# A change to a kernel

A Trainium2 kernel in raw Bass. Each change is traced through the code before it is run; then its result is given, and at the end why.

## The inputs

From the reference program:

~~~python
D_MODEL = 1024
BATCH = 1
SEQ = 512
DEPTH = 1
NSA_HEADS = 8
NSA_KV_GROUPS = 2
NSA_HPG = NSA_HEADS // NSA_KV_GROUPS
NSA_HEAD_DIM = 64
N_NSA_BRANCH = 3
CMP_LEN = 32
CMP_STRIDE = 16
CMP_HIDDEN = 128
SLC_LEN = 64
SLC_TOPK = 16
WINDOW = 512
Q_BLOCK = 128
FORCE_SCORE = 1.0e4
GLA_HEADS = 4
GLA_DK = 64
GLA_DV = 128
GLA_GATE_RANK = 16
GLA_GATE_TAU = 16.0
GLA_CHUNK = 64
ROPE_THETA = 500000.0
ROPE_DIM = NSA_HEAD_DIM // 4
D_FF = (8 * D_MODEL + 3 * 256 - 1) // (3 * 256) * 256
EPS = 1e-6
NEG_INF = -1e30
NSA_Q_COLS = NSA_HEADS * NSA_HEAD_DIM
NSA_KV_COLS = N_NSA_BRANCH * 2 * NSA_KV_GROUPS * NSA_HEAD_DIM
NSA_GATE_COLS = NSA_HEADS * N_NSA_BRANCH
GLA_QK_COLS = GLA_HEADS * GLA_DK
GLA_V_COLS = GLA_HEADS * GLA_DV
MERGE_COLS = 2 * D_MODEL
IN_COLS = NSA_Q_COLS + NSA_KV_COLS + NSA_GATE_COLS + 2 * GLA_QK_COLS + 2 * GLA_V_COLS + GLA_GATE_RANK + MERGE_COLS
DEPTH_2 = 4
N_MIXERS = 3
N_MLA_LAYERS = (DEPTH_2 + 2) // 3
N_SWA_LAYERS = (DEPTH_2 + 1) // 3
def setup_inputs(seed=0):
    out = dict(first_inputs(seed))
    for name, value in second_inputs(seed + 1).items():
        if name != "x":
            out[name + "_2"] = value
    return out
def setup_inputs(seed=0):
    import zlib
    import numpy as np
    out = dict(_drawn_inputs(seed))
    spreads = {}
    factors = {'norm_mix': 3.541,
     'cmp_pe_k': 8.0,
     'cmp_pe_v': 3.364,
     'gla_gate_b': 3.56,
     'gla_norm': 7.549,
     'norm_ffn': 4.023,
     'norm_final': 2.828,
     'mla_q_norm_2': 8.0,
     'mla_kv_norm_2': 8.0,
     'swa_sinks_2': 8.0}
    for name, (base, spread) in spreads.items():
        noise = np.random.default_rng([zlib.crc32(name.encode()), seed]).standard_normal(out[name].shape)
        drawn = base * np.exp(spread * noise) if base else spread * noise
        out[name] = jnp.asarray(drawn.astype(out[name].dtype))
    for name, factor in factors.items():
        out[name] = (out[name] * factor).astype(out[name].dtype)
    return out
~~~

## The kernel

This version passes the check below. Parts that the changes do not touch are left out, as marked.

~~~python
import numpy as np
import concourse.bass as bass
from concourse import mybir
from contextlib import ExitStack
F = mybir.dt.float32
R = mybir.dt.float32r
B16 = mybir.dt.bfloat16
I32 = mybir.dt.int32
ALU = mybir.AluOpType
ACT = mybir.ActivationFunctionType
AX = mybir.AxisListType
mult, add, sub = ALU.mult, ALU.add, ALU.subtract
T = 512
D = 1024
NT = 4
RAW_SLOTS = 3
W_SLOTS = 5
AHEAD = 3
PIECE = 1024
# ... lines 20 to 22 left out
ALL = slice(None)
LEVELS = (256, 128, 64, 32, 16, 8, 4, 2, 1)
HALVES = (slice(0, 512), slice(512, D))
TURNS = (((0, 0),), ((1, 0),), ((0, 1), (0, 3)), ((1, 1), (1, 3)), ((0, 2), (1, 2)))
PLACE = (0, 512, 1024, 896)
# ... lines 28 to 33 stand in the diff
def half(h):
    return slice(64 * (h % 2), 64 * (h % 2) + 64)
def pair(p, *ix):
    return [t[ix] for t in p]
def by_rows(w):
    return w.rearrange("(a p) n -> p a n", p=128)
def cut(src, n):
    k, per = src.shape[1], max(1, PIECE // n)
    return [(src[:, j:min(j + per, k), :], min(per, k - j)) for j in range(0, k, per)]
# ... lines 43 to 48 left out
    def next(self, *key):
        self.n += self.by
        if key and not self.counted:
            self.values[key] = self.n
        return (self.sem, self.by)
    def now(self):
        return (self.sem, self.n)
    def at(self, *key):
        return (self.sem, self.values[key] if self.counted else self.values.get(key, 0))
class Engine:
    def __init__(self, raw):
        self.raw, self.seen = raw, {}
    def wait_ge(self, *events):
        for sem, value in events:
            if value > self.seen.get(sem.name, 0):
                self.raw.wait_ge(sem, value)
                self.seen[sem.name] = value
def paced_steps(n, jobs, slots, score, value, after=lambda p: [], gates=False):
# ... lines 67 to 70 left out
        for kind, x in these:
# ... lines 72 to 106 left out
def program(nc, A, out):
    top = ExitStack()
    with top:
        names = {}
        def signal(name, by=1):
            return Signal(top.enter_context(nc.semaphore(name)), by)
        def alloc(cm, name, shape, dt=F, side="left"):
            names[name] = names.get(name, 0) + 1
            return cm.enter_context(nc.sbuf_tensor(f"{name}_{names[name]}", shape, dt, side=side))
        XT = (alloc(top, "XTh", [128, 8, T], R), alloc(top, "XTl", [128, 8, T], R))
        Wh = [alloc(top, "Wh", [128, PIECE], R) for i in range(W_SLOTS)]
        Wl = [alloc(top, "Wl", [128, PIECE], R) for i in range(W_SLOTS)]
        X = alloc(top, "X", [128, NT, D], side="right")
        Wr = [alloc(top, "Wr", [128, PIECE], side="right") for i in range(RAW_SLOTS)]
# ... lines 121 to 123 left out
        PS = [top.enter_context(nc.psum_tensor(f"PS{i}", [128, 512], F)) for i in range(8)]
        IDN = CST[:, C_ID:C_ID + 128]
        x_in = A["x"].rearrange("o (i p) d -> p (o i) d", p=128)
        def attention(cm, depth=2):
            return [alloc(cm, "P", [128, 2, 1280]) for _ in range(depth)], alloc(cm, "PT", [128, 2, 1280]), alloc(cm, "sm", [128, 24])
        def splits(cm, name, shape, **k):
            return [alloc(cm, name + "hl"[i], shape, R, **k) for i in range(2)]
# ... lines 131 to 134 left out
        with ExitStack() as cm:
            OB, OA = splits(cm, "OB", [128, 4, T]), splits(cm, "OA", [128, 4, T])
            with ExitStack() as c1:
# ... lines 138 to 141 left out
                KC, VC = alloc(c1, "KC", [128, 32]), alloc(c1, "VC", [32, 2, 64])
# ... lines 143 to 170 left out
            with ExitStack() as c1:
                MT = splits(c1, "MT", [128, 8, T])
                MG = [alloc(c1, "sg", [128, T]) for _ in range(2)]
                H1 = alloc(c1, "H", [128, 2, D])
        GV = [X[:, i // 2, HALVES[i % 2]] for i in range(NT)]
        GR = [X[:, 2 + i // 2, HALVES[i % 2]] for i in range(NT)]
        GE = [GB[:, 0, c] for c in HALVES]
        ON = GB[:, 1, :]
        def GA(f):
            return X[:, f % 4, :].rearrange("p (h d c) -> p d h c", h=2, d=2)[:, f // 4]
        def GF(f):
            return NB[f][:, :] if f < 7 else GB[:, 1, 0:T]
# ... lines 183 to 192 stand in the diff
            m_QT, m_KT = alloc(cm, "QT", [128, T]), alloc(cm, "KT", [128, T])
            QRT, KRT = alloc(cm, "QRT", [128, 8, T]), alloc(cm, "KRT", [128, T])
            m_V = alloc(cm, "V", [128, NT, D])
            with ExitStack() as c1:
                QN, KN = alloc(c1, "QN", [128, 384]), alloc(c1, "KN", [128, 256])
# ... lines 198 to 204 left out
        with ExitStack() as cm:
            s_QT, s_KT = alloc(cm, "QT", [128, 8, T]), alloc(cm, "KT", [128, 4, T])
            s_V, s_GT = alloc(cm, "V", [128, NT, 256]), alloc(cm, "GT", [128, 8, T])
            SB = [alloc(cm, "SB", [128, 2, T]) for _ in range(2)]
# ... lines 209 to 222 left out
        before = {"mix": "n0", "ffn": "mix", "mla0": "ffn", "swa": "mla0", "fox": "swa", "mla1": "fox"}
# ... lines 224 to 251 left out
        cst_in = signal("cst_in", 16)
        x_loaded, x_again = ([signal(f"{n}{i}", 16) for i in range(NT)] for n in ("x_loaded", "x_again"))
        gain_in = [signal(f"gain_in{j}", 16) for j in range(2)]
        raw_in = [signal(f"raw_in{i}", 16) for i in range(RAW_SLOTS)]
        weight_hi, weight_lo = signal("weight_hi"), signal("weight_lo")
        weight_used = signal("weight_used")
        psum_full = signal("psum_full")
        scores_full, turned_full, values_full = signal("scores_full"), signal("turned_full"), signal("values_full")
        by_act, by_dve = signal("by_act"), signal("by_dve")
# ... lines 261 to 273 stand in the diff
            e = Engine(raw)
            pe = raw
            idle, tenants = list(range(6)), {b: [] for b in range(8)}
            count = [0]
            def take(key):
                b = idle.pop(0)
                bank[key] = PS[b]
                return b
            def done(signal, *key):
                if not signal.counted:
                    due[signal, key] = min(count[0] + AHEAD + (key[:2] == ("swa", 1)), len(used) + W_SLOTS)
                return signal.next(*key)
            def give(b, *events, at=8):
                tenants[b] = events
# ... lines 288 to 298 stand in the diff
                return [t[0:p, a * n + c0:a * n + c1] for t in (Wh[i % W_SLOTS], Wl[i % W_SLOTS])]
            def mm3(o, l, r, start, stop):
                pe.matmul(o, l[0], r[1], start=start, stop=False)
                pe.matmul(o, l[1], r[0], start=False, stop=False)
                return pe.matmul(o, l[0], r[0], start=False, stop=stop)
            def columns(src):
                srcs = src if isinstance(src, list) else [(src, 0)]
                n = max(x[1] + x[0].shape[2] for x in srcs)
                return weight(srcs, n), n, srcs[0][0].shape[1]
            def proj_T(key, src, rhs, ready, *readers):
                i, n, kts = columns(src)
                b = take(key)
                e.wait_ge(weight_lo.at(i), *free(b), *ready)
                for a in range(kts):
                    ins = mm3(PS[b][0:n, :], part(i, a, n), pair(rhs, ALL, a, ALL), a == 0, a == kts - 1)
                ins.then_inc(*done(psum_full, *key))
                used[i] = psum_full.now()
                give(b, *readers)
            def first_T(s, products):
                ws = [(columns(src), take(key)) for key, src, _ in products]
                for h in range(2):
                    c = slice(256 * h, 256 * h + 256)
                    for f, (((i, n, kts), b), (key, _, _)) in enumerate(zip(ws, products)):
                        if h == 0 and f in (1, len(ws) - 1):
                            turn_tile(before[s], 2 if f == 1 else 3)
                        e.wait_ge(weight_lo.at(i), *free(b), normed(before[s], 2 * h + 1))
                        for a in range(kts):
                            ins = mm3(PS[b][0:n, c], part(i, a, n), pair(XT, ALL, a, c), a == 0, a == kts - 1)
                        if h:
                            ins.then_inc(*done(psum_full, *key))
# ... lines 329 to 331 left out
            def first_N(s, key, src, n, reader):
                bs = [take((*key, t)) for t in range(NT)]
# ... lines 334 to 337 left out
                for h in range(2):
                    for f, (i, a1, k) in enumerate(ws):
                        if h == 0 and f in (1, len(ws) - 1):
                            turn_tile(before[s], 2 if f == 1 else 3)
                        for t in (2 * h, 2 * h + 1):
                            e.wait_ge(weight_lo.at(i), *free(bs[t]), normed(before[s], t))
                            for a in range(k):
                                ins = mm3(PS[bs[t]][:, 0:n], pair(XT, ALL, a1 + a, tile(t)), part(i, a, n), a1 + a == 0, a1 + a == a0 - 1)
                            if a1 + k == a0:
                                ins.then_inc(*done(psum_full, *key, t))
                                if t == 3:
                                    used[i] = psum_full.now()
                            elif t == 3:
                                ins.then_inc(*weight_used.next())
# ... lines 352 to 366 left out
            def proj_N(key, parts, n, lhs, ready, reader):
                bs = [take((*key, t)) for t in range(NT)]
# ... lines 369 to 379 left out
            def turn_tile(s, i):
                H = rms.get(s)
                src = X[:, i, :] if H is None else H[:, i % 2, :]
# ... lines 383 to 387 left out
            def outproj(s, src, lhs, ready, norm=True, turned=True):
                bs = [[take(("y", s, i, c)) for c in range(2)] for i in range(NT)]
                kts = src.shape[1]
                tail = (4 if turned else 5) if norm else 1
                for a in range(kts - tail):
                    w = weight([(src[:, a:a + 1, :], 0)], D)
                    for i in range(NT):
                        for c in range(2):
                            e.wait_ge(weight_lo.at(w), *free(bs[i][c]), *ready(a))
                            ins = mm3(PS[bs[i][c]][:, :], pair(lhs, ALL, a, tile(i)), part(w, 0, D, 512 * c, 512 * c + 512), a == 0, False)
                    ins.then_inc(*weight_used.next())
                    used[w] = weight_used.now()
                ws = [(weight([(src[:, a:a + 1, :], 0)], D), a) for a in range(kts - tail, kts)]
                for i in range(NT):
                    if i == 0 and tail == 5:
                        for c in range(2):
                            for w, a in ws[:4]:
                                e.wait_ge(weight_lo.at(w), *free(bs[i][c]), *ready(a))
                                mm3(PS[bs[i][c]][:, :], pair(lhs, ALL, a, tile(i)), part(w, 0, D, 512 * c, 512 * c + 512), a == 0, False)
                    for c in range(2):
                        for w, a in ws[4:] if i == 0 and tail == 5 else ws:
                            e.wait_ge(weight_lo.at(w), *free(bs[i][c]), *ready(a))
                            ins = mm3(PS[bs[i][c]][:, :], pair(lhs, ALL, a, tile(i)), part(w, 0, D, 512 * c, 512 * c + 512), a == 0, a == kts - 1)
                            if i == NT - 1 and c == 1 and a < kts - 1:
                                ins.then_inc(*weight_used.next())
                                used[w] = weight_used.now()
                        ins.then_inc(*done(psum_full, "y", s, i, c))
                        give(bs[i][c], (by_dve, ("y" if s in ("ffn0", "ffn1", *rms) else "normed", s, i, c)))
                    if norm and turned and i in (1, 2):
                        turn_tile(s, i - 1)
                used[ws[-1][0]] = psum_full.at("y", s, NT - 1, 1)
            def scores(s, p, products, ready):
                bs = {(u, i): take(("score", s, p, u, i)) for i in (1, 2, 3) for u in range(2)}
# ... lines 421 to 434 left out
            def turn(s, p, Ps):
                P = Ps[p % len(Ps)]
# ... lines 437 to 467 left out
            bs = [take(("gr", t)) for t in range(NT)]
# ... lines 469 to 587 left out
            for kind, x in gla_steps:
                if kind == "job":
                    nsa_job(x)
                elif kind == "level":
                    dp, li = x
                    m = 0 if li == 0 else LEVELS[li - 1]
                    bs = [take(("gl", dp, li, hh)) for hh in range(2)]
# ... lines 595 to 616 left out
                elif kind == "sum":
                    dp = x
                    give_last()
                    bs = [take(("gs", dp, j)) for j in range(2)]
# ... lines 621 to 637 left out
                    sums = bs
# ... lines 639 to 645 left out
            P, PT, _ = n_att
            ob = [None]
            def c_turn(a):
                for u in range(2):
                    b = take(("c_turn", a, u))
                    e.wait_ge(by_dve.at("pc", a), *free(b))
                    transposes(b, [(PC[:, u, i, 0:31], 128 * i) for i in range(NT)], ("c_turn", a, u), psum_full)
                    give(b, (by_act, ("c_turn", a, u)))
            for kind, x in nsa_steps:
# ... lines 655 to 660 left out
                elif kind == "score":
                    if c == 0:
                        if a:
                            c_turn(a - 1)
                        bs = [take(("cmp", a, u)) for u in range(2)]
                        for i in range(NT):
                            for u, b in enumerate(bs):
                                e.wait_ge(*free(b), *ready)
                                ins = pe.matmul(PS[b][:, 32 * i:32 * i + 31], QR[half(u), a, tile(i)], KC[half(u), 0:31], start=True, stop=True)
                        ins.then_inc(*done(psum_full, "cmp", a))
# ... lines 671 to 677 left out
                elif kind == "value":
                    if c == 0:
                        ob[0] = take(("nsa_o", a))
                    e.wait_ge(*free(ob[0]))
# ... lines 682 to 685 left out
                    if c:
                        give(ob[0], (by_dve, ("nsa_o", a)))
            wa, wb = A["w_up_nsa"][0].rearrange("(u a p) n -> u p a n", u=2, p=64), by_rows(A["w_up_gla"][0])
            for f in range(8):
                proj_T(("ub", f), wb[:, :, tile(f)], OB, [by_dve.at("go", 1, 1)], (by_dve, ("ub", f)))
                proj_T(("ua", f), [(wa[u][:, :, tile(f)], 0, 64 * u) for u in range(2)], OA, [by_dve.at("nsa_o", 3)], (by_dve, ("ua", f)))
            outproj("mix", by_rows(A["w_out"][0]), MT, lambda a: [by_dve.at("mt", a)])
# ... lines 693 to 706 stand in the diff
                w = by_rows(A["mla_w_in_2"][li])
                P, PT, _ = m_att
                first_N(s, (s, "ca"), w[:, :, 0:336], 336, by_dve)
                proj_N((s, "cb"), cut(w[:, :, 336:672], 336), 336, XT, lambda t: [x_ready], by_dve)
                w_q = A["mla_w_q_up_2"][li].rearrange("(a p) (h c) -> p a h c", p=128, c=96)
                w_kv = A["mla_w_kv_up_2"][li].rearrange("(a p) (h c) -> p a h c", p=128, c=128)
# ... lines 713 to 725 left out
                for i in range(NT):
                    b = take((s, "ct", i))
                    e.wait_ge(by_dve.at(s, "cn", i), *free(b))
                    transposes(b, [(CN[:, i, tile(j)], 128 * j) for j in range(4)], (s, "ct", i), psum_full)
                    give(b, (by_dve, (s, "ck", i)))
                for key, c0, n, ready in (("ck1", 512, 128, "cn"), ("ckr", 672, 32, "kr")):
                    b = take((s, key))
                    e.wait_ge(by_dve.at(s, ready, 3) if ready == "cn" else by_dve.at(s, ready), *free(b))
# ... lines 734 to 739 left out
                for c in range(4):
                    b = take((s, "qt", c))
                    e.wait_ge(by_dve.at(s, "qn", 3), *free(b))
# ... lines 743 to 771 left out
            for kind, x in swa_steps:
# ... lines 773 to 781 left out
                elif kind == "score":
                    for t in range(2):
                        bs = [take(("score", s, x, u, t)) for u in range(2)]
# ... lines 785 to 803 left out
                elif kind == "value":
                    b = take((s, "o", x))
                    e.wait_ge(by_act.at("turned", s, x, 1, 0), by_dve.at("turned", s, x, 1, 1), *free(b), by_dve.at(s, "v", 3))
# ... lines 807 to 812 left out
                    ins.then_inc(*done(values_full, s, x))
# ... lines 814 to 817 left out
            P, PT, _ = f_att
# ... lines 819 to 831 left out
            for kind, x in fox_steps:
# ... lines 833 to 840 left out
                elif kind == "value":
                    b = take((s, "o", x))
                    e.wait_ge(by_dve.at(s, "v", x // 4, 3), *free(b))
# ... lines 844 to 847 left out
        def scalar(raw):
            e = Engine(raw)
            act = raw
            parts = [0]
            def weights(signal, *key):
                rounded(due[signal, key])
            def rounded(n):
# ... lines 855 to 864 stand in the diff
                e.wait_ge(signal.at(*key))
            def logs():
                act.preload_act_table_set("natural_log_exp_and_others")
            def gains(s, *rows):
                for j, r in enumerate(rows):
                    act.dma_start(GB[:, j, :], r.rearrange("(o n) -> o n", o=1).broadcast_to([128, D])).then_inc(*gain_in[j].next(s))
            def square(s, i, c, ready):
                H = H2 if s == "ffn" else rms[s]
# ... lines 873 to 877 left out
                act.activation(H[:, i % 2, HALVES[c]], X[:, i, HALVES[c]], ACT.Square, accum_out=ST[:, i, 4 + c:5 + c]).then_inc(
                    *by_act.next("square", s, i, c))
            def rsqrt(key, dst, q, v, scale=1.0):
# ... lines 881 to 883 left out
                act.activation(dst, q, ACT.Exp, scale=-0.5).then_inc(*by_act.next("rsqrt", *key))
            def turned_tile(s, i, wait=after):
                for c in range(2):
                    wait(psum_full, "xt", s, i, c)
                    ps = bank["xt", s, i, c][:, :].rearrange("p (j t) -> p j t", j=4)
                    act.copy(XT[0][:, 4 * c:4 * c + 4, tile(i)], ps).then_inc(*by_act.next("xt_hi", s, i, c))
            def new_stage(s):
                turned_tile(before[s], 3)
                e.wait_ge(normed(before[s], 3))
            def norm_tail(s):
                for i in range(NT):
# ... lines 895 to 904 left out
                    else:
                        e.wait_ge(by_dve.at("mean", s, i))
                        for c in range(2):
                            act.activation(X[:, i, HALVES[c]], bank["y", s, i, c][:, :], ACT.Square, bias=st[:, 2:3], accum_out=st[:, 4 + c:5 + c]).then_inc(
# ... lines 909 to 912 left out
            def high(dst, src, *key):
                act.copy(dst, src).then_inc(*by_act.next(*key))
            def exps(s, p, Ps, sm):
                P = Ps[p % len(Ps)]
# ... lines 917 to 925 left out
            def normalise(s, p, Ps, sm):
                P = Ps[p % len(Ps)]
# ... lines 928 to 1104 left out
            for f in range(8):
# ... lines 1106 to 1109 left out
                act.mul(MT[0][:, f, :], MG[f % 2][:, :], 0.5).then_inc(*by_act.next("mt_hi", f))
                if f >= 4:
                    act.dma_start(X[:, f - 4, :], x_in[:, f - 4, :]).then_inc(*x_again[f - 4].next("all"))
            logs()
            norm_tail("mix")
# ... lines 1115 to 1135 stand in the diff
                s = f"mla{li}"
                P, PT, sm = m_att
                n = 3 * li
                e.wait_ge(by_dve.at("normed", before[s], 3, 1))
                gains(s, A["ln_g_2"][n], A["ln_b_2"][n])
                new_stage(s)
                act.dma_start(QN[:, :], A["mla_q_norm_2"][li:li + 1, :].broadcast_to([128, 384])).then_inc(*norm_in[0].next(s))
                act.dma_start(KN[:, :], A["mla_kv_norm_2"][li:li + 1, :].broadcast_to([128, 256])).then_inc(*norm_in[1].next(s))
# ... lines 1144 to 1269 left out
        def vector(raw):
# ... lines 1271 to 1290 left out
            def rms_tile(s, i):
                st = ST[:, i, :]
                H = rms[s]
# ... lines 1294 to 1336 left out
            def residual(s, alpha, i, c, x_ready=None):
                cs = HALVES[c]
                e.wait_ge(psum_full.at("y", s, i, c), *([x_ready] if x_ready else []))
                y = bank["y", s, i, c][:, :]
                if alpha == ALPHA:
                    ve.scalar_tensor_tensor(y, X[:, i, cs], alpha, y, mult, add, accum_out=ST[:, i, c:c + 1]).then_inc(
                        *by_dve.next("y", s, i, c))
                else:
                    ve.scalar_tensor_tensor(X[:, i, cs], X[:, i, cs], alpha, y, mult, add).then_inc(*by_dve.next("y", s, i, c))
# ... lines 1346 to 1350 left out
                    (rms_tile if s in ("mix", "ffn") else layer_tile)(s, i)
                    if i == 3 and s != "mla1":
                        turned_tile(s, i - 1)
            def low(dst, src, hi, *key):
                ve.tensor_tensor(dst, src, hi.bitcast(F), sub).then_inc(*by_dve.next(*key))
            def copy(dst, src, *key):
                ve.tensor_copy(dst, src).then_inc(*by_dve.next(*key))
# ... lines 1358 to 1379 left out
            def normalise(s, p, Ps, sm, gate=None, between=lambda: None):
                P = Ps[p % len(Ps)]
# ... lines 1382 to 1386 left out
                    ve.tensor_tensor(r, r, gate, mult).then_inc(*by_dve.next("sums", s, p))
# ... lines 1388 to 1455 left out
            def nsa_job(name):
# ... lines 1457 to 1491 left out
                elif name == "co":
                    for j in range(2):
                        for g in range(2):
                            b = bank["co", j, g]
                            o, dst = ((b[64 * g:64 * g + 64, 0:31], KC[64 * g:64 * g + 64, 0:31]) if j == 0
# ... lines 1497 to 1503 left out
            def differences(dp, li):
                m = LEVELS[li]
                src = GC
                e.wait_ge(by_dve.now())
                if m >= 128:
                    src = S
# ... lines 1510 to 1588 left out
            for kind, x in nsa_steps:
# ... lines 1590 to 1593 left out
                elif kind == "score":
                    if c == 0:
# ... lines 1596 to 1598 left out
                        ve.tensor_tensor(p, p, unseen, add).then_inc(*by_dve.next())
                        e.wait_ge(by_dve.now())
                        ve.reduce_max(k[:, 0:8].rearrange("p (u i) -> p u i", u=2), p, AX.X, negate=True).then_inc(*by_dve.next())
                        e.wait_ge(by_dve.now())
                        ve.tensor_tensor(p, p, k[:, 0:8].rearrange("p (u i) -> p u i", u=2).unsqueeze(3).broadcast_to([128, 2, NT, 31]), add).then_inc(
                            *by_dve.next("pc_in", a))
                    else:
                        sums, r = (k[:, n:n + 8].rearrange("p (u i) -> p u i", u=2) for n in (8, 16))
                        e.wait_ge(by_act.at("pc", a))
                        ve.reduce_sum(sums, p, AX.X).then_inc(*by_dve.next())
# ... lines 1609 to 1614 left out
                        ve.tensor_tensor(p, p, r.unsqueeze(3).broadcast_to([128, 2, NT, 31]), mult).then_inc(*by_dve.next("pc", a))
# ... lines 1616 to 1624 left out
            for f in range(8):
# ... lines 1626 to 1628 left out
                ve.scalar_tensor_tensor(gb, gb, 1.0, bank["ub", f][:, :], add, mult).then_inc(*by_dve.next("ub", f))
                e.wait_ge(by_act.at("ga", f), psum_full.at("ua", f))
                ve.scalar_tensor_tensor(split(ga), GA(f), 1.0, split(bank["ua", f][:, :]), add, mult).then_inc(*by_dve.next("ua", f))
                e.wait_ge(by_dve.now())
                ve.tensor_tensor(ga, ga, gb, add).then_inc(*by_dve.next("merged", f))
                e.wait_ge(by_act.at("mt_hi", f), by_dve.now())
# ... lines 1635 to 1653 stand in the diff
                    e.wait_ge(psum_full.at(*key, i))
                    copy(dst(i), bank[(*key, i)][:, 0:n], *key, i)
            def mla(li):
                s = f"mla{li}"
                P, PT, sm = m_att
                turned_tile(before[s], 3)
                for k, c0 in (("ca", 0), ("cb", 336)):
                    rows(s, (s, k), lambda i: CN[:, i, c0:c0 + 336], 336)
# ... lines 1662 to 1741 left out
            def biased(x, u):
                B, m = SB[u], s_sm[u]
# ... lines 1744 to 1808 left out
            ve.tensor_tensor_scan(FZ[:, :], FT[:, :], FC[:, :], 0.0, mult, add).then_inc(*by_dve.next())
            for k in range(3):
# ... lines 1811 to 1813 left out
                for j in range(2):
                    ve.tensor_scalar(CB[j][32 * k:32 * k + 32, :], FP[:, :], CST[0:32, C_FOX + 2 * j:C_FOX + 2 * j + 1],
                                     CST[0:32, C_FOX + 2 * j + 1:C_FOX + 2 * j + 2], mult, add).then_inc(*by_dve.next())
                if k < 2:
                    ve.tensor_copy(FT[:, :], FP[:, :]).then_inc(*by_dve.next())
                    e.wait_ge(by_dve.now())
                    ve.tensor_tensor(FZ[:, :], FZ[:, :], FT[:, :], sub).then_inc(*by_dve.next())
            keys(s, "k0", 0)
            def select(x):
                if x:
                    e.wait_ge(scores_full.at(s, x - 1, 1, 3))
# ... lines 1825 to 1852 left out
                    gated(s, x)
            norm_tail(s)
            mla(1)
        def gpsimd(raw):
# ... lines 1857 to 1864 stand in the diff
                    cs = slice(m * q // parts, m * (q + 1) // parts)
                    ins = raw.tensor_tensor(l[:, cs], r[:, cs], h[:, cs].bitcast(F), sub)
                ins.then_inc(*weight_lo.next(i))
        def sync(raw):
            e = Engine(raw)
            raw.dma_start(X[:, 0, HALVES[1]], x_in[:, 0, HALVES[1]]).then_inc(*x_loaded[0].next("first"))
            raw.dma_start(CST[:, :], A["cst"][:, 0:C_GLA]).then_inc(*cst_in.next("all"))
# ... lines 1872 to 1884 stand in the diff
                    e.wait_ge(by_dve.at("normed", "mla1", i, c))
                    raw.dma_start(o_v[:, i, HALVES[c]], X[:, i, HALVES[c]]).then_inc(*stored[i].next("all"))
            for i in range(NT):
                e.wait_ge(stored[i].at("all"))
        engines = (tensor, scalar, vector, gpsimd, sync)
        for write in engines:
            write(Blank())
        for s in signals:
# ... lines 1893 to 1946 left out
~~~

## The check

Each version is built for the chip and then run in the instruction-level simulator with its race detector on. The run must end, and the outputs must be finite and agree with the reference within bounds. A version can fail by a data race, a semaphore race, a deadlock, NaN or inf, wrong values, a read of memory that it has not written, or a refusal by the build. The simulator fills memory that was never written with NaN and refuses most reads of bytes that still belong to an earlier tile.

## Change 1, to the kernel above

~~~diff
--- before.py
+++ after.py
@@ -28,6 +28,7 @@
 BY_ACT = (1, 3)
 SCORES = ((0, 1, 0), (1, 1, 0), (0, 2, 0), (0, 0, 384), (1, 2, 0), (1, 0, 384), (0, 3, 0), (1, 3, 0))
 HOST, LAST = (2, 1, 2, 3), (0, 1, 0, 3)
+CHUNKS = ((0, 8), (8, 8), (16, 6))
 BANDS = [(j, i) for j in range(NT) for i in (j, j + 1) if i < NT]
 def tile(i):
     return slice(128 * i, 128 * i + 128)
@@ -183,10 +184,13 @@
         def split(x):
             return x.rearrange("p (h c) -> p h c", h=2)
         with ExitStack() as cm:
-            HT = [splits(cm, "HT", [128, 8, T]) for _ in range(2)]
-            H2 = alloc(cm, "H", [128, 2, D])
+            FS = splits(cm, "FS", [128, 7, 4, 256])
+            HT = [t.rearrange("p f q t -> p (f q t)")[:, 0:6 * T].rearrange("p (f t) -> p f t", t=T) for t in FS]
             SG = [alloc(cm, "sg", [128, T]) for _ in range(2)]
-            HF = [alloc(cm, "hf", [128, T]) for _ in range(2)]
+            HF, SF, U = (alloc(cm, n, [128, 4, 256]) for n in ("hf", "sf", "u"))
+            WO, W4 = alloc(cm, "WO", [128, 4, D]), alloc(cm, "W4", [128, 4, T])
+            W13 = [alloc(cm, "W13", [128, 2, T]) for _ in range(2)]
+            H2 = WO[:, 0:2, :]
         with ExitStack() as cm:
             CQ, CK = splits(cm, "CQ", [128, 3, T]), splits(cm, "CK", [128, 2, T])
             m_GT = alloc(cm, "GT", [128, 8, T])
@@ -261,13 +265,38 @@
         gla_in = [signal(f"gla_in{j}", 16) for j in range(4)]
         cmp_in = [signal(f"cmp_in{j}", 16) for j in range(2)]
         mask_in, sink_in, bias_in = signal("mask_in", 16), signal("sink_in", 16), signal("bias_in", 16)
+        odd_in = [signal(f"odd_in{q}", 16) for q in range(4)]
         norm_in = [signal(f"norm_in{j}", 16) for j in range(2)]
         row_zero, row_in = signal("row_zero"), signal("row_in", 16)
         stored = [signal(f"stored{i}", 16) for i in range(NT)]
-        signals = [row_zero, row_in, cst_in, *x_loaded, *x_again, *gain_in, *raw_in, weight_hi, weight_lo, weight_used, psum_full, scores_full,
+        signals = [row_zero, row_in, cst_in, *x_loaded, *x_again, *gain_in, *raw_in, *odd_in, weight_hi, weight_lo, weight_used, psum_full, scores_full,
                    turned_full, values_full, by_act, by_dve, *gla_in, *cmp_in, mask_in, sink_in, bias_in, *norm_in, *stored]
         pieces, used, bank, due = [], {}, {}, {}
         beside_scans = [0]
+        homes, ring, ringed, even, odd_loads = [], {}, [], {}, {}
+        def raw_of(i):
+            kind, c, q = homes[i]
+            if kind == "sums":
+                return W13[q % 2][:, :, :].rearrange("p a n -> p (a n)")
+            if kind == "odd":
+                return WO[:, q, :]
+            if kind == "fours":
+                return W4[:, 2 * q:2 * q + 2, :].rearrange("p a n -> p (a n)")
+            return Wr[ring[i] % RAW_SLOTS][:, :]
+        def loaded(i):
+            return raw_in[ring[i] % RAW_SLOTS].at(i)
+        def split_ready(i):
+            kind, c, q = homes[i]
+            if kind in ("even", "sums"):
+                return by_dve.at("w2" if kind == "even" else "w13", c, q)
+            if kind == "odd":
+                return odd_in[q].at(c)
+            if kind == "fours":
+                return by_dve.at("w4", c, 2 * q + 1)
+            return loaded(i)
+        def low_done(i):
+            kind, c, q = homes[i]
+            return by_dve.at("w4_lo", c, q) if kind == "fours" else weight_lo.at(i)
         def normed(s, i):
             return by_dve.at("xt", s, i, 1)
         def tensor(raw):
@@ -288,11 +317,15 @@
                 idle.insert(at, b)
             def free(b):
                 return [s.at(*key) for s, key in tenants[b]]
-            def weight(srcs, n):
+            def weight(srcs, n, home=("ring", 0, 0)):
                 i = count[0]
                 count[0] += 1
                 if i == len(pieces):
                     pieces.append((srcs, srcs[0][0].shape[2] if len(srcs) == 1 else n))
+                    homes.append(home)
+                    if home[0] in ("ring", "even"):
+                        ring[i] = len(ringed)
+                        ringed.append(i)
                 return i
             def part(i, a, n, c0=0, c1=None, p=128):
                 c1 = n if c1 is None else c1
@@ -693,14 +726,57 @@
             wg, wu, wd = by_rows(A["w_ffn_gate"][0]), by_rows(A["w_ffn_up"][0]), by_rows(A["w_ffn_down"][0])
             first_T("ffn", [((nm, f), m[:, :, tile(f)], [(reader, (nm, f))]) for f in range(2)
                             for nm, m, reader in (("fg", wg, by_act), ("fu", wu, by_dve))])
-            f0 = 0
-            for g, n in enumerate((8, 7, 7)):
+            def seven(c, f0):
+                whole, sums = [(wd[:, f0:f0 + 1, :], 0)], [(wd[:, f0:f0 + 1, :], 0)]
+                A, B, C, E = ([take(("dn", c, x, v)) for v in range(2)] for x in "ABCE")
+                def product(bs, v, w, h, j, q, start, stop):
+                    e.wait_ge(low_done(w), *free(bs[v]), by_dve.at("fs", c, q))
+                    f = [t[:, j, q, tile(v)] for t in FS]
+                    return mm3(PS[bs[v]][:, :], f, part(w, 0, D, 512 * h, 512 * h + 512), start, stop)
+                for q in range(4):
+                    w2 = weight([(wd[:, f0 + 2 * q:f0 + 2 * q + 1, :], 0)], D, ("even", c, q))
+                    even[c, q] = w2
+                    w13 = weight(sums, D, ("sums", c, q))
+                    for bs, w, h, j, x in ((A, w2, 0, 0, "A"), (B, w2, 1, 5, "B"), (C, w13, 0, 4, "C"), (E, w13, 1, 3, "E")):
+                        for v in range(2):
+                            ins = product(bs, v, w, h, j, q, q == 0, q == 3)
+                            if q == 3:
+                                ins.then_inc(*done(psum_full, "dn", c, x, v))
+                        if h:
+                            if q < 3:
+                                ins.then_inc(*weight_used.next())
+                            used[w] = weight_used.now() if q < 3 else psum_full.now()
+                for v in range(2):
+                    give(B[v], (by_dve, ("dn", c, "B", v)))
+                for q in range(4):
+                    wo = weight(whole, D, ("odd", c, q))
+                    if q % 2 == 0:
+                        w4 = weight(sums, D, ("fours", c, q // 2))
+                    for bs, w, h, j, x, read in ((A, wo, 0, 1, "A2", by_act.at("dn", c, "A", 1)), (C, wo, 1, 6, "C2", by_dve.at("dn", c, "C", 1)),
+                                                 (E, w4, q % 2, 2, "E2", by_dve.at("dn", c, "E", 1))):
+                        e.wait_ge(read)
+                        for v in range(2):
+                            ins = product(bs, v, w, h, j, q, False, q == 3)
+                            if q == 3:
+                                ins.then_inc(*done(psum_full, "dn", c, x, v))
+                        if h:
+                            if q < 3:
+                                ins.then_inc(*weight_used.next())
+                            used[w] = weight_used.now() if q < 3 else psum_full.now()
+                for bs, x in ((A, "A2"), (C, "C2"), (E, "E2")):
+                    for v in range(2):
+                        give(bs[v], (by_dve, ("dn", c, x, v)))
+            for c, (f0, n) in enumerate(CHUNKS):
                 for f in range(f0, f0 + n):
                     if f >= 2:
+                        if c < 2 and f0 + 3 <= f < f0 + 7:
+                            odd_loads[count[0]] = (c, f - f0 - 3, wd[:, 2 * f - f0 - 5:2 * f - f0 - 4, :])
                         proj_T(("fg", f), wg[:, :, tile(f)], XT, [normed("mix", 3)], (by_act, ("fg", f)))
                         proj_T(("fu", f), wu[:, :, tile(f)], XT, [normed("mix", 3)], (by_dve, ("fu", f)))
-                outproj("ffn" if g == 2 else f"ffn{g}", wd[:, f0:f0 + n, :], HT[g % 2], lambda a: [by_dve.at("ht", f0 + a)], norm=g == 2)
-                f0 += n
+                if c < 2:
+                    seven(c, f0)
+                else:
+                    outproj("ffn", wd[:, f0:f0 + n, :], HT, lambda a: [by_dve.at("ht", f0 + a)])
             def mla(li):
                 s = f"mla{li}"
                 x_ready = normed(before[s], 3)
@@ -855,10 +931,10 @@
                 while parts[0] < min(len(pieces), n):
                     i = parts[0]
                     m = pieces[i][0][0][0].shape[1] * pieces[i][1]
-                    e.wait_ge(raw_in[i % RAW_SLOTS].at(i))
+                    e.wait_ge(split_ready(i))
                     if i >= W_SLOTS:
                         e.wait_ge(used[i - W_SLOTS])
-                    act.copy(Wh[i % W_SLOTS][:, 0:m], Wr[i % RAW_SLOTS][:, 0:m]).then_inc(*weight_hi.next(i))
+                    act.copy(Wh[i % W_SLOTS][:, 0:m], raw_of(i)[:, 0:m]).then_inc(*weight_hi.next(i))
                     parts[0] += 1
             def after(signal, *key):
                 weights(signal, *key)
@@ -1115,21 +1191,27 @@
             e.wait_ge(by_dve.at("normed", "mix", 3, 1))
             gains("ffn", A["norm_final"])
             new_stage("ffn")
-            f0 = 0
-            for n in (8, 7, 7):
+            for c, (f0, n) in enumerate(CHUNKS):
                 for f in range(f0, f0 + n):
-                    s = f % 2
+                    s, q = f % 2, (f - f0) // 2
                     after(psum_full, "fg", f)
                     if f >= 2:
-                        e.wait_ge(by_dve.at("ht", f - 2))
+                        e.wait_ge(by_dve.at("fu", f - 2))
                     act.activation(SG[s][:, :], bank["fg", f][:, :], ACT.Silu).then_inc(*by_act.next("fg", f))
-                    g = (f >= 8) + (f >= 15)
-                    if g == 2:
-                        after(psum_full, "y", "ffn0", 3, 1)
                     weights(psum_full, "fu", f)
-                    e.wait_ge(by_dve.at("fu", f))
-                    high(HT[g % 2][0][:, f - f0, :], HF[s][:, :], "ht_hi", f)
-                f0 += n
+                    if c == 2:
+                        e.wait_ge(by_dve.at("fu", f))
+                        high(HT[0][:, f - f0, :], HF[:, 2 * s:2 * s + 2, :].rearrange("p a t -> p (a t)"), "ht_hi", f)
+                    elif s:
+                        e.wait_ge(by_dve.at("fu", f))
+                        high(FS[0][:, 0, q, :], HF[:, 0, :], "fs_hi", c, q)
+                        high(FS[0][:, 1:3, q, :], HF[:, 2:4, :], "fs_hi", c, q)
+                        e.wait_ge(by_dve.at("sf", c, q))
+                        high(FS[0][:, 3:7, q, :], SF[:, :, :], "fs_hi", c, q)
+                if c < 2:
+                    for v in range(2):
+                        after(psum_full, "dn", c, "A", v)
+                        act.copy(U[:, 2 * v:2 * v + 2, :].rearrange("p a t -> p (a t)"), bank["dn", c, "A", v][:, :]).then_inc(*by_act.next("dn", c, "A", v))
             logs()
             norm_tail("ffn")
             def mla(li):
@@ -1635,19 +1717,75 @@
                 ve.scalar_tensor_tensor(MT[1][:, f, :], ga, 0.5, MT[0][:, f, :].bitcast(F), mult, sub).then_inc(*by_dve.next("mt", f))
             norm_tail("mix", 1.0, lambda i: x_again[i].at("all"))
             turned_tile("mix", 3)
-            f0 = 0
-            for g, n in enumerate((8, 7, 7)):
+            def sums(c, q):
+                i = even[c, q]
+                r, o, t = raw_of(i), WO[:, q, :], W13[q % 2]
+                e.wait_ge(loaded(i), odd_in[q].at(c), by_dve.now())
+                if c or q >= 2:
+                    e.wait_ge(weight_lo.at(even[(c, q - 2) if q >= 2 else (c - 1, q + 2)] + 1))
+                ve.tensor_tensor(t[:, 0, :], r[:, HALVES[0]], r[:, HALVES[1]], add).then_inc(*by_dve.next())
+                ve.tensor_tensor(t[:, 1, :], r[:, HALVES[1]], o[:, HALVES[1]], add).then_inc(*by_dve.next("w13", c, q))
+                e.wait_ge(by_dve.now())
+                ve.tensor_tensor(r[:, HALVES[1]], t[:, 0, :], o[:, HALVES[1]], add).then_inc(*by_dve.next("w2", c, q))
+                e.wait_ge(by_dve.now())
+                ve.tensor_tensor(W4[:, q, :], r[:, HALVES[1]], o[:, HALVES[0]], add).then_inc(*by_dve.next("w4", c, q))
+            def fours(c, h):
+                i = homes.index(("fours", c, h)) if homes else 0
+                e.wait_ge(weight_hi.at(i))
+                low(Wl[i % W_SLOTS][:, :], raw_of(i), Wh[i % W_SLOTS][:, :], "w4_lo", c, h)
+            for c, (f0, n) in enumerate(CHUNKS):
                 for f in range(f0, f0 + n):
-                    s = f % 2
-                    e.wait_ge(by_act.at("fg", f), psum_full.at("fu", f))
-                    ve.tensor_tensor(HF[s][:, :], SG[s][:, :], bank["fu", f][:, :], mult).then_inc(*by_dve.next("fu", f))
-                    e.wait_ge(by_act.at("ht_hi", f))
-                    low(HT[g % 2][1][:, f - f0, :], HF[s][:, :], HT[g % 2][0][:, f - f0, :], "ht", f)
-                f0 += n
-                if g < 2:
-                    for i in range(NT):
-                        for c in range(2):
-                            residual(f"ffn{g}", 1.0, i, c)
+                    s, q = f % 2, (f - f0) // 2
+                    e.wait_ge(by_act.at("fg", f), psum_full.at("fu", f), by_dve.now())
+                    hf = HF[:, 2 * s:2 * s + 2, :].rearrange("p a t -> p (a t)")
+                    ve.tensor_tensor(hf, SG[s][:, :], bank["fu", f][:, :], mult).then_inc(*by_dve.next("fu", f))
+                    if c == 2:
+                        e.wait_ge(by_act.at("ht_hi", f))
+                        low(HT[1][:, f - f0, :], hf, HT[0][:, f - f0, :], "ht", f)
+                        continue
+                    if f == f0 + 7:
+                        sums(c, 2)
+                    if s:
+                        e.wait_ge(by_dve.now())
+                        ve.tensor_tensor(SF[:, 0:2, :], HF[:, 0:4:3, :], HF[:, 1, :].unsqueeze(1).broadcast_to([128, 2, 256]), sub).then_inc(*by_dve.next())
+                        e.wait_ge(by_dve.now())
+                        ve.scalar_tensor_tensor(SF[:, 2, :], SF[:, 1, :], -1.0, HF[:, 0, :], mult, sub).then_inc(*by_dve.next())
+                        e.wait_ge(by_dve.now())
+                        ve.scalar_tensor_tensor(SF[:, 3, :], SF[:, 2, :], -1.0, HF[:, 2, :], mult, sub).then_inc(*by_dve.next("sf", c, q))
+                        e.wait_ge(by_act.at("fs_hi", c, q))
+                        low(FS[1][:, 0, q, :], HF[:, 0, :], FS[0][:, 0, q, :], "fs", c, q)
+                        low(FS[1][:, 1:3, q, :], HF[:, 2:4, :], FS[0][:, 1:3, q, :], "fs", c, q)
+                        low(FS[1][:, 3:7, q, :], SF[:, :, :], FS[0][:, 3:7, q, :], "fs", c, q)
+                    if f == f0 + 6:
+                        sums(c, 0)
+                        sums(c, 1)
+                if c < 2:
+                    sums(c, 3)
+                    fours(c, 0)
+                    for v in range(2):
+                        u = U[:, 2 * v:2 * v + 2, :].rearrange("p a t -> p (a t)")
+                        e.wait_ge(by_act.at("dn", c, "A", v), psum_full.at("dn", c, "B", v))
+                        ve.tensor_tensor(u, u, bank["dn", c, "B", v][:, :], add).then_inc(*by_dve.next("dn", c, "B", v))
+                    for x in "CE":
+                        for v in range(2):
+                            e.wait_ge(psum_full.at("dn", c, x, v))
+                            y = X[:, v + 2, HALVES[1]]
+                            ve.tensor_tensor(y, y, bank["dn", c, x, v][:, :], sub).then_inc(*by_dve.next("dn", c, x, v))
+                    e.wait_ge(by_dve.now())
+                    for v in range(2):
+                        u = U[:, 2 * v:2 * v + 2, :].rearrange("p a t -> p (a t)")
+                        y = X[:, v + 2, HALVES[0]]
+                        ve.tensor_tensor(y, y, u, add).then_inc(*by_dve.next())
+                        y = X[:, v::2, HALVES[1]]
+                        ve.tensor_tensor(y, y, u.unsqueeze(1).broadcast_to([128, 2, 512]), sub).then_inc(*by_dve.next())
+                    fours(c, 1)
+                    e.wait_ge(by_dve.now())
+                    for x, i, h, op in (("A2", 0, 0, add), ("C2", 0, 1, sub), ("E2", 2, 0, add)):
+                        for v in range(2):
+                            e.wait_ge(psum_full.at("dn", c, x, v))
+                            y = X[:, v + i, HALVES[h]]
+                            ve.tensor_tensor(y, y, bank["dn", c, x[0], v][:, :], op).then_inc(*by_dve.next("dn", c, x, v))
+                    e.wait_ge(by_dve.now())
             norm_tail("ffn", 1.0)
             def rows(s, key, dst, n):
                 for i in range(NT):
@@ -1857,8 +1995,10 @@
             e = Engine(raw)
             raw.memset(ROW[:, HALVES[0]], 0.0).then_inc(*row_zero.next("all"))
             for i, (srcs, n) in enumerate(pieces):
+                if homes[i][0] == "fours":
+                    continue
                 m = srcs[0][0].shape[1] * n
-                r, h, l = Wr[i % RAW_SLOTS], Wh[i % W_SLOTS], Wl[i % W_SLOTS]
+                r, h, l = raw_of(i), Wh[i % W_SLOTS], Wl[i % W_SLOTS]
                 e.wait_ge(weight_hi.at(i))
                 parts = 4 if i < beside_scans[0] else 1
                 for q in range(parts):
@@ -1872,13 +2012,23 @@
             for i, (srcs, n) in enumerate(pieces):
                 if 1 <= i < NT:
                     raw.dma_start(X[:, i, :], x_in[:, i, :]).then_inc(*x_loaded[i].next("first"))
-                if i >= RAW_SLOTS:
-                    e.wait_ge(weight_lo.at(i - RAW_SLOTS))
+                if i in odd_loads:
+                    c, q, src = odd_loads[i]
+                    if c:
+                        e.wait_ge(weight_lo.at(homes.index(("odd", c - 1, q))), by_dve.at("w4", c - 1, q))
+                    else:
+                        e.wait_ge(normed("mix", 3))
+                    raw.dma_start(WO[:, q, :].unsqueeze(1), src).then_inc(*odd_in[q].next(c))
+                if i not in ring:
+                    continue
+                slot = ring[i] % RAW_SLOTS
+                if ring[i] >= RAW_SLOTS:
+                    e.wait_ge(weight_lo.at(ringed[ring[i] - RAW_SLOTS]))
                 for src, c, *p0 in srcs:
                     p, a, m = src.shape
                     rows = slice(p0[0], p0[0] + p) if p0 else slice(0, 128)
-                    dst = Wr[i % RAW_SLOTS][rows, 0:a * n].rearrange("p (a n) -> p a n", n=n)[:, :, c:c + m]
-                    raw.dma_start(dst, src).then_inc(*raw_in[i % RAW_SLOTS].next(i))
+                    dst = Wr[slot][rows, 0:a * n].rearrange("p (a n) -> p a n", n=n)[:, :, c:c + m]
+                    raw.dma_start(dst, src).then_inc(*raw_in[slot].next(i))
             o_v = out.rearrange("o (i p) d -> p (o i) d", p=128)
             for i in range(NT):
                 for c in range(2):
~~~

### Trace

1. Hunks in order.
- `CHUNKS` is (0,8), (8,8), (16,6).
- `FS` is two tensors [128,7,4,256]. `HT` views their first 6·512 columns. `SF`, `U`, `WO`, `W4` and `W13` are new, `HF` becomes one tensor, and `H2` aliases `WO[:, 0:2]`.
- `odd_in` semaphores are added, with the tables `homes`, `ring`, `ringed`, `even`, `odd_loads` and the helpers `raw_of`, `split_ready`, `low_done`.
- `weight` records a home.
- PE gains `seven`, which takes eight banks per chunk.
- ACT's split waits on `split_ready`, writes `FS` highs and copies bank A to `U`.
- DVE gains `sums`, `fours`, the `SF` forms and in-place updates of `X`.
- Pool skips `fours`.
- Sync loads `WO` and uses a ring numbered by `ringed`.

2. Space. The old scope is 64+8+4+4 = 80 KiB. The new one is 56+4+12+16+8+8 = 104 KiB. The later MLA scope holds 12+8+16+4+18+16 = 74 KiB, and its attention buffers add about 30 KiB. If these are live together, about 104 KiB already fits. The lines that allocate `m_att` are left out, so no refusal can be shown.

3. Algebra. `HF` holds A11, A21 (even f, token halves) and A12, A22 (odd f). `SF` gives A11−A21, A22−A21, A21−A22−A11 and A11+A22−A21−A12. The weights become [B11 | S], [B11+B12 | B12+B22], [B21 | B22] and S+B21, where S = B11+B12+B22.
- C11 = A11·B11 + A12·B21, from A2.
- C12 = −U−C2. With U = A11·B11+(A21−A22−A11)S this leaves A11·B12+A12·B22.
- C21 = U+E2 = A21·B11+A22·B21.
- C22 = −U−C−E = A21·B12+A22·B22.

The arithmetic is right. Tile v maps to X tiles v and v+2.

4. Is the right odd row loaded? For f = f0+3, `2 * f - f0 - 5` is f0+1 with q=0. For f0+6 it is f0+7 with q=3. Both match `even` rows f0+2q. The first `WO` load waits `normed("mix", 3)`, after the last read of the mix scratch.

5. PSUM. A, C and E are started at q=0, read out, then extended with start=False. The bits stay set, so the products add. The reads are closed by `e.wait_ge(read)` for key v=1 before either v is written. Bank B is given back behind `by_dve` "dn" B.

6. Deadlock in chunk 0. Let fg7 be piece p. Then even0 is p+2, sums0 p+3, up to sums3 p+9, odd0 p+10, fours0 p+11, odd1 p+12, odd2 p+13, fours1 p+14, odd3 p+15.
- ACT splits even0 in `weights(psum_full, "fu", 6)`. `by_act` fg 6 is already out, so DVE reaches `sums(0,0)`.
- `sums(0,2)` wants the low of p+3, which ACT splits in `after(psum_full, "fg", 7)` before the activation that DVE needs.
- `sums(0,3)` wants the low of p+5, split under "dn" A, where due is p+13. Splitting p+12 needs `used[p+7]`, which is q=2 on PE.
- fours1 is split inside `after(... "fg", 8)`, where p+19 needs `used[p+14]`. DVE's `fours(0,1)` needs only the high of p+14, issued earlier.

No cycle appears.

7. `Wl` for fours is written by DVE after `weight_hi.at(i)`, which follows ACT's wait on `used[i - W_SLOTS]`. The slot is free. `W13[q % 2]` is rewritten after the low of the previous sums piece. `W4` is rewritten in chunk 1 only after DVE itself waited `weight_hi` of both fours. These are closed.

8. Raw ring slot of an even piece: who reads it last? `sums` does, in this order:
- `ve.tensor_tensor(r[:, HALVES[1]], ...).then_inc(*by_dve.next("w2", c, q))`
- `ve.tensor_tensor(W4[:, q, :], r[:, HALVES[1]], o[:, HALVES[0]], add).then_inc(*by_dve.next("w4", c, q))`

The second still reads `r`. With even0 at ring number r+2, even3 is r+5, the same slot modulo 3. Sync's wait for it is `weight_lo.at(ringed[ring[i] - RAW_SLOTS])`, the low of even0. Pool waited `weight_hi` of even0, and ACT waited `split_ready`, which is "w2" with value n. "w4" is n+1.

9. Does another edge supply n+1? Sync's waits before even3 are the lows of fg7 and fu7 for even1 and even2, both earlier pieces. The `odd_loads` of chunk 0 wait only for mix. ACT's split of even0 also waits `used[p-3]`, a PE event from before. Pool reaches the low of even0 straight after its high. Nothing carries "w4" (0,0), so the DMA writes 1024 columns of the slot while the W4 read of columns 512–1023 is unordered with it. The same gap holds for even1 and the fg8 load: ACT has by then waited on "w2" (0,1), not "w4" (0,1). Sync's `by_dve.at("w4", c - 1, q)` protects `WO` in chunk 1, not the ring. In time, ACT's copy and Pool's subtraction normally outlast the W4 add, so the values would likely be right. A detector of missing order still reports it.

10. DVE updates of `X` in the "CE" loop: C v=0 does `y -= bank` on `X[:, 2, HALVES[1]]`, C v=1 on X[3], then E v=0 reads and writes `X[:, 2, HALVES[1]]` again. The only wait between is `psum_full.at("dn", c, "E", 0)`, a PE event that precedes any knowledge of DVE's C update. `by_dve.now()` comes only after the loop. The Trainium skill says the Vector drain does not make a same-engine read after write safe and that a semaphore is the ordering. One intervening op removed the stale read in measurement, so values may survive, but no semaphore orders the pair.

11. Remaining places. The `U` sums wait `by_dve.now()` before use. The final A2, C2, E2 updates touch disjoint parts. `SF` steps each wait. `low` of `FS` waits the last "fs_hi". Operands of DVE have at most one PSUM input, and `X[:, v::2, ...]` keeps the partition dimension whole. `H2` over `WO` is written after PE has consumed all odd pieces.

12. Weighing: algebra and progress hold. Two accesses have no ordering edge on any schedule: the ring slot reload against the W4 read, and the C/E pair on `X`. The ring slot reload is met first. The forecast is a data race. The remaining doubt is whether the detector judges by order or by overlap in time.

Verdict before the run: it fails with a data race (chance of passing: 24 in 100).

### Result

The version failed with a data race.

~~~text
RaceCondition: Single-core race (core 0)
WRITE(Wr_3) without proper synchronization with prior op READ(Wr_3) which is DVE instruction #638, but this WRITE is only synchronized with DVE instructions through #637. The current op is SDMA packets on HWDGE queue of SP (qSPDynamicHW) engines 0,1,2,3,4,5,6,7,8,9,10,11,12,13,14,15 (#104 on engine 0).
Prior Instruction I-13803 : DVE TensorTensor wait:S[by_dve]>=637 out=[dt.float32@W4_1_set:[[2048, 128], [1, 512]]] in=[dt.float32@Wr_3_set+512:[[1024, 128], [1, 512]], dt.float32@WO_1_set:[[4096, 128], [1, 512]]] op=AluOpType.add  update:S[by_dve]++1
Current Instruction I-17295 :  SP DMACopy wait:S[weight_lo]>=84 out=[dt.float32@Wr_3_set:[[1024, 128], [1, 1024]]] in=[dt.float32@in_w_ffn_down_set+786432:[[1024, 128], [1, 1024]]] queue=qSPDynamicHW mode=Copy oob_is_err=True cce_op=AluOpType.bypass single_packet=False ant_dge_precooked=True  update:S[raw_in2]+=16
~~~

## Trying a fix

Steps 8 and 9 found it: DVE #638 is the `W4` read of `Wr_3`, `by_dve` 637 is "w2", and the SP write behind `weight_lo` 84 inherits only that. ACT's even split must await "w4", which the reload then inherits. Step 10's C/E pair needs a wait too.

~~~diff
--- before.py
+++ after.py
@@ -289,5 +289,5 @@
             kind, c, q = homes[i]
             if kind in ("even", "sums"):
-                return by_dve.at("w2" if kind == "even" else "w13", c, q)
+                return by_dve.at("w4" if kind == "even" else "w13", c, q)
             if kind == "odd":
                 return odd_in[q].at(c)
@@ -1768,4 +1768,5 @@
                         ve.tensor_tensor(u, u, bank["dn", c, "B", v][:, :], add).then_inc(*by_dve.next("dn", c, "B", v))
                     for x in "CE":
+                        e.wait_ge(by_dve.now())
                         for v in range(2):
                             e.wait_ge(psum_full.at("dn", c, x, v))
~~~

Every even slot's reload now follows "w4" through `weight_hi` and `weight_lo`. That add directly follows "w2" in DVE order and awaits no other engine, so no cycle arises. The wait inside the "CE" loop orders the repeated updates of `X[:, 2:4, HALVES[1]]` and counts only issued increments. No space changes. What remains is a later fault the first race hid, chiefly in the second chunk, left-out lines or the value bounds; a pass is likelier than not. Chance of passing: 77 in 100.

The patched version stopped with an error in the simulator.

~~~text
RuntimeError: I-3109: start=False matmul into PS4 outside an open accumulation group in that PSUM bank (none started, already stopped, or the data belongs to another group): missing start=True?
~~~

### A second try, on top of the first

The race no longer stops the run; a PSUM fault it hid does. The message refuses a start=False matmul into PS4 outside an open group. In `seven`, A, C and E get stop at q == 3, then the second loop's `product(bs, v, w, h, j, q, False, q == 3)` extends those closed groups, so step 5's reasoning from the bits falls short. In PE's order the second loop first extends A at v=0, so PS4 is that bank. Leaving the groups open would make ACT and DVE read unfinished groups. The second sums therefore start afresh at q == 0, and DVE must supply the first sums they no longer hold: A from `U` before B joins it, added to C11; C subtracted from C12; E added to C21. Each keyed read stays last, so `read` still covers both.

~~~diff
--- before.py
+++ after.py
@@ -757,5 +757,5 @@
                         e.wait_ge(read)
                         for v in range(2):
-                            ins = product(bs, v, w, h, j, q, False, q == 3)
+                            ins = product(bs, v, w, h, j, q, q == 0, q == 3)
                             if q == 3:
                                 ins.then_inc(*done(psum_full, "dn", c, x, v))
@@ -1766,9 +1766,14 @@
                         u = U[:, 2 * v:2 * v + 2, :].rearrange("p a t -> p (a t)")
                         e.wait_ge(by_act.at("dn", c, "A", v), psum_full.at("dn", c, "B", v))
+                        y = X[:, v, HALVES[0]]
+                        ve.tensor_tensor(y, y, u, add).then_inc(*by_dve.next())
+                        e.wait_ge(by_dve.now())
                         ve.tensor_tensor(u, u, bank["dn", c, "B", v][:, :], add).then_inc(*by_dve.next("dn", c, "B", v))
-                    for x in "CE":
+                    for x, i, h, op in (("C", 0, 1, sub), ("E", 2, 0, add)):
                         e.wait_ge(by_dve.now())
                         for v in range(2):
                             e.wait_ge(psum_full.at("dn", c, x, v))
+                            y = X[:, v + i, HALVES[h]]
+                            ve.tensor_tensor(y, y, bank["dn", c, x, v][:, :], op).then_inc(*by_dve.next())
                             y = X[:, v + 2, HALVES[1]]
                             ve.tensor_tensor(y, y, bank["dn", c, x, v][:, :], sub).then_inc(*by_dve.next("dn", c, x, v))
~~~

Each restarted bank opens its own group after its last reader's event, and no matmul is added. C11 gains A plus A2, C12 loses U, C and C2, C21 gains U, E and E2, and C22 is unchanged. The new updates of `X` within one pass are disjoint, with waits between passes. No new event crosses engines, so no cycle is added. The second chunk and the reuse of `WO` as `H2` have perhaps not run yet and carry most of the risk. Chance of passing: 77 in 100.

The patched version passed the check.

The pass confirms the patched version in the simulator; it was not run on a chip. Waiting for "w4" cures the ring race, at the cost of the overlap of ACT's even split with the `W4` add. The first try's "must await" is too strong: Sync's reload could instead wait for "w4" itself. Restarting A, C and E removes the refused extension but gives up adding the second products onto the first inside PSUM: DVE makes six more adds or subtractions per chunk. The restart answers the simulator's rule; no fault of the extension on a chip was shown. The wait between C and E was not tested alone.

## Why change 1 failed

The rule, that a DMA write needs an ordering edge from every earlier read of the bytes it overwrites, comes from the first message. The old ring wait sufficed in the earlier kernel because the slot's readers there were ACT's copy and Pool's subtraction.

The second fault falls under the simulator's rule, stated in its message: a matmul with start=False, issued as here, must extend a group that is still open in its bank. `seven` closed A, C and E at q == 3 and then extended them.

On a chip nothing holds the DMA back from the read either, though ACT's copy and Pool's subtraction normally take longer than one 512-column add. Harm is unclear and was not run. For the second fault, the Trainium skill's page on PSUM says that ending a group has no observable effect and the bits stay set until the next first matmul in that bank and quadrant, so a chip would likely add as intended; that was not run.

The trace in hindsight. The forecast was right. Steps 8 and 9 decided it: same slot for even0 and even3, "w2" at n against "w4" at n+1. Step 8 is wrong only where it answers "who reads it last?" with `sums`: ACT's copy and Pool's subtraction also read the slot after "w2", unordered with the `W4` add, and step 9 itself expects them to end later.

Step 10 is false in "The only wait between is `psum_full.at("dn", c, "E", 0)`": the wait for C v=1 also stands between. It too is a PE event, so the C/E pair on `X` stays unordered. The patched version orders that pair with `e.wait_ge(by_dve.now())` at the head of each pass; whether the detector would report it was not run.

Step 5 looked at the written bits and not at the group: "The bits stay set, so the products add" is no ground for the simulator to accept the extension. The run after the first try was refused there, so step 12 missed a fault that stood behind the race.

The result settles step 12's doubt: the detector reported a missing order. Step 9's remark that values would likely be right is a timing guess, not run.

To carry over. When a change gives a staging buffer a new reader on another engine, find that reader's last access and check that the reload waits for its increment, directly or through a chain of waits, and not only for an earlier one that the old release chain happens to carry. When a matmul extends a sum, check also that no stop has closed its group, since the simulator can refuse such an extension.
